# A change to a kernel

A Trainium2 kernel in raw Bass. Each change is traced through the code before it is run; then its result is given, and at the end why.

## The inputs

From the reference program:

~~~python
D_MODEL = 1024
BATCH = 1
SEQ = 256
DEPTH = 1
DEC_BATCH = 8
DEC_SEQ = 1
PAST_LEN = 2048
PAGE_SIZE = 128
N_MIXERS = 2
SSD_EXPAND = 2
SSD_INNER = SSD_EXPAND * D_MODEL
SSD_HEAD_DIM = 64
SSD_HEADS = SSD_INNER // SSD_HEAD_DIM
SSD_GROUPS = 8
SSD_HPG = SSD_HEADS // SSD_GROUPS
SSD_STATE = 128
SSD_CONV = 4
SSD_CHUNK = 128
SSD_GN = SSD_GROUPS * SSD_STATE
SSD_CONV_DIM = SSD_INNER + 2 * SSD_GN
SSD_IN_DIM = SSD_INNER + SSD_CONV_DIM + SSD_HEADS
SC_WIDTH = 3
N_EXPERTS = 32
TOP_K = 4
D_EXPERT = D_MODEL
SWIGLU_LIMIT = 7.0
SWIGLU_ALPHA = 1.702
EPS = 1e-5
kernel_name = 'hybrid_ssd_shortconv_moe_adaln_step'
~~~

The reference program's inputs, by name, type and shape:

~~~text
x_prompt: float32 [1, 256, 1024]
x_sample: float32 [8, 1, 1024]
c_prompt: float32 [1, 1024]
c_sample: float32 [8, 1024]
state_ssm: float32 [8, 32, 64, 128]
state_ssm_conv: float32 [8, 3, 4096]
state_sconv: float32 [8, 2, 1024]
ada_w: float32 [1, 1024, 6144]
ada_b: float32 [1, 6144]
norm1_w: float32 [1, 1024]
norm2_w: float32 [1, 1024]
ssd_w_in: float32 [1024, 6176]
ssd_conv_w: float32 [4, 4096]
ssd_conv_b: float32 [4096]
ssd_dt_bias: float32 [32]
ssd_A_log: float32 [32]
ssd_D: float32 [32]
ssd_norm_w: float32 [2048]
ssd_w_out: float32 [2048, 1024]
sc_w_in: float32 [1024, 3072]
sc_conv_w: float32 [3, 1024]
sc_w_out: float32 [1024, 1024]
router_w: float32 [1, 1024, 32]
router_b: float32 [1, 32]
moe_w_gate_up: float32 [1, 32, 1024, 2048]
moe_b_gate_up: float32 [1, 32, 2048]
moe_w_down: float32 [1, 32, 1024, 1024]
moe_b_down: float32 [1, 32, 1024]
final_norm_w: float32 [1024]
~~~

## The kernel

This version passes the check below. Parts that the changes do not touch are left out, as marked.

~~~python
from contextlib import ExitStack
import concourse.bass as bass
from concourse import mybir
F32 = mybir.dt.float32
I32 = mybir.dt.int32
U32 = mybir.dt.uint32
ALU = mybir.AluOpType
ACT = mybir.ActivationFunctionType
AX = mybir.AxisListType
P = 128
D = 1024
KT = D // P
NP = 256
NS = 8
NT = NP + NS
ROWS = (128, 128, NS)
INNER = 2 * D
HEADS, HD = 32, 64
GROUPS, HPG, STATE = 8, 4, 128
CONV = 4
XC = INNER // P
GC = GROUPS
NCH = XC + 2 * GC
CDIM = NCH * P
CH = 128
NSLOT = 5
NE = 32
TOPK = 4
CAP = 64
MAXPASS = -(-NT // CAP)
LIMIT = 7.0
ALPHA = 1.702
EPS = 1e-5
SEQR = 3 + NP + 4 * NS
SEQC = SEQR - 3
ADA, WIN = "ada", "win"
UNITS = [(ADA, 0), (ADA, 1), (WIN, 4096), (ADA, 2), (WIN, 5120), (ADA, 3), (WIN, 2048), (ADA, 4), (WIN, 3072),
         (ADA, 5), (WIN, 1024), (WIN, 0)]
CHUNKS = []
for _u, (_kind, _col) in enumerate(UNITS):
    if _kind == WIN:
        for _j in ((4, 5, 6, 7, 0, 1, 2, 3) if _col == D else range(8)):
            _c = _col // P + _j
            CHUNKS.append((_u, _j, "z", _c) if _c < XC else (_u, _j, "c", _c - XC))
NCONV = NCH
UNIT_A = [u for u, (k, _) in enumerate(UNITS) if k == ADA]
def build(nc, io):
    with ExitStack() as ctx:
        def sb(name, shape, dt=F32):
            return ctx.enter_context(nc.sbuf_tensor(name, shape, dt))
        def sem(name):
            return ctx.enter_context(nc.semaphore(name))
        mod_d = nc.dram_tensor("mod_d", (9, 4, D), F32, kind="Internal").ap()
        dd_d = nc.dram_tensor("dd_d", (HEADS, 2, NS), F32, kind="Internal").ap()
        acs_d = nc.dram_tensor("acs_d", (HEADS, 2, CH), F32, kind="Internal").ap()
        bc_d = nc.dram_tensor("bc_d", (P, P), F32, kind="Internal").ap()
        BIG = sb("BIG", [P, 24, D])
        XBr = sb("XBr", [P, NCH * NT])
        XT = sb("XT", [P, 3, D])
        SZr = sb("SZr", [P, XC * NT])
        U = sb("U", [P, 10496])
        def cut(base, a, n, **kw):
            v = base[:, a:a + n]
            if kw:
                (k, m), = kw.items()
                v = v.rearrange(f"p ({k} x) -> p {k} x", **{k: m})
            return v
        W = [BIG[:, 8 * i:8 * i + 8, :] for i in range(3)]
        XB = XBr[:, :].rearrange("p (c t) -> p c t", t=NT)
        SZ = SZr[:, :].rearrange("p (c t) -> p c t", t=NT)
        xn = cut(XBr, 0, 3072, t=3)
        CR = XBr[0:9, 3072:4096]
        junk = cut(XBr, 4096, 1024)
        AB = cut(SZr, 0, 1536, u=6)
        MS = cut(SZr, 1536, 1536, u=6)
        dtt = [SZr[0:HEADS, 3072 + i * NT:3072 + (i + 1) * NT] for i in range(4)]
        h1T = cut(U, 0, KT * NT, k=KT)
        RW = cut(U, 2112, 4 * SEQR, k=4)
        HT = cut(U, 3276, NCH * 24, c=NCH)
        CV = cut(U, 4044, 3 * SEQC, k=3)
        HI = U[0:24, 4908:4908 + CDIM]
        BCb = [U[:, 7980:7980 + 2048].rearrange("p (j n) -> p j n", n=P),
               U[:, 2112:2112 + 2048].rearrange("p (j n) -> p j n", n=P)]
        TT = sb("TT", [P, 4, 11, 8])
# ... lines 85 to 91 left out
        bcT = U[:, 10156:10284]
        acsT = dtt[2][:, 0:2 * CH].rearrange("p (c l) -> p c l", c=2)
        cw = sb("cw", [P, P])
        pv = sb("pv", [P, 56])
        m1 = sb("m1", [P, 2, KT, 9])
        scT = sb("scT", [P, KT, 32])
        WDT = sb("WDT", [P, KT, 32])
        DDc = WDT[:, :, :].rearrange("p k h -> p (k h)").rearrange("p (c q s) -> p c q s", c=XC, q=2)
        dd = sb("dd", [HEADS, 2, NS])
        dtok = sb("dtok", [P, 4, 32])
        acst = sb("acst", [P, 2, 32])
        dcy = sb("dcy", [P, 2, 32])
        dec1 = sb("dec1", [P, 32])
        Dbc = sb("Dbc", [P, 32])
# ... lines 106 to 111 left out
        BF = BIG[:, :, :].rearrange("p a b -> p (a b)")
        bcA = [BF[:, o:o + 4096].rearrange("p (h l) -> p h l", h=HEADS) for o in (0, 8192)]
        prevT = BF[:, 4096:6144]
        LT = [bcA[0][:, HPG * i:HPG * i + HPG, :] for i in range(GROUPS)]
# ... lines 116 to 119 left out
        SR = [v.rearrange("p (c n) -> p c n", n=P) for v in
# ... lines 121 to 126 left out
        gsel = BF[0:GROUPS, 14848:15872].rearrange("p (g l) -> p g l", g=GROUPS)
        onecol = sb("onecol", [P, 2 * GROUPS - 1])
        MB = U[:, 0:8192].rearrange("p (q u f) -> p q u f", q=2, u=4)
        n2b = U[:, 3072:4096]
# ... lines 131 to 133 left out
        BR = XBr[:, 6144:8192]
        h2T = XBr[:, 3072:5184].rearrange("p (k t) -> p k t", k=KT)
        BD = U[:, 4096:5120]
# ... lines 137 to 141 left out
        G = [U[:, 2048 + 192 * i:2240 + 192 * i].rearrange("p (t j) -> p t j", t=3) for i in range(2)]
        o = 8192
        def small(n):
            nonlocal o
            o += n
            return U[:, o - n:o]
        Gw = small(384).rearrange("p (t d j) -> p t d j", t=3, d=2)
        SwT = small(3 * P)
# ... lines 150 to 156 left out
        oh = small(4 * NE).rearrange("p (k e) -> p k e", k=4)
        pw = small(4 * NE).rearrange("p (k e) -> p k e", k=4)
        m8 = small(8)
        ixf = small(8)
        ex = small(8)
        assert o <= 10496
        ix = sb("ix", [P, 8], U32)
        iota = sb("iota", [P, 64])
        thr = sb("thr", [1, 4])
        cnt = sb("cnt", [1, 8])
        PSB = [ctx.enter_context(nc.psum_tensor(f"PS{i}", [P, 512], F32)) for i in range(6)]
        PGU = ctx.enter_context(nc.psum_tensor("PGU", [P, 2, 512], F32))
        PS = [PGU[:, 0, :], PGU[:, 1, :]] + [b[:, :] for b in PSB]
        names = """ld_x ld_c ld_par ld_hist ld_wdt ld_ab ld_hs ld_D ld_rt ld_n2 ld_bd ld_br ld_fn
        consts_pool consts_dve silu_c cT_ps scT_ok par_ps par_ok hist_ps hist_ok ada_ps ms_ok xn_ok xnT_ps h1_act
        h1_dve m1_ps m1_ok dt_ps chunk_ps chunk_evac conv_done silu_done dtTok_ps dtok_ok acs_ps acs_ok
        bcs_ok bcs_ps bcT_ok dt_t dt_e dt_u dt_l dt_ok dec_ok dd_ok s_dd s_ddl s_acs s_bcd tl_ps tl_ok s_tl s_mod s_mb
        s_scaled item_done samp_ok
        xtok_ps xtok_ok st_act diag_ok cb_ps lt_ok exp_ok mt_ok ce_ok cts_ok y_ps y_ok st_ps st_ok dcy_ok xdec_ok lastx
        hf_ps hf_ok s_hf sq_ok gn_ps gn_rt gn_rc gn_bc gn_ok pool_set ss_ok rt3_ok wo_ps h2_ok h2T_ps h2T_ok lg_ps rt_m rt_e rt_p rt_k pos_ps np_ok
        moe_ready ld_half
        gu_used gath_ps sc_ps actT_ps hgT_ps swT_ps dn_used d_bs d_guf d_G d_g d_act d_add d_t d_gw a_actT
        a_sig a_hg a_hgT a_swT a_o y_done s_out s_y ch_dve ch_act ch_pool""".split()
        S = {n: sem(n) for n in names}
        ld_w = [sem(f"ld_w{i}") for i in range(3)]
        ld_wo = [sem(f"ld_wo{i}") for i in range(2)]
        ld_bc = [sem(f"ld_bc{i}") for i in range(2)]
        ld_s = [sem(f"ld_s{i}") for i in range(NSLOT)]
        st_s = [sem(f"st_s{i}") for i in range(NSLOT)]
        ld_bcb = [sem(f"ld_bcb{i}") for i in range(2)]
        gu_ld = [sem(f"gu_ld{i}") for i in range(4)]
        dn_ld = [sem(f"dn_ld{i}") for i in range(2)]
        gu_w = io["moe_w_gate_up"]
        dn_w = io["moe_w_down"]
        state_rows = io["state_ssm"].rearrange("s h p n -> s (h p) n")
        state_out = io["new_ssm_sample"].rearrange("s h p n -> s (h p) n")
        def gu_src(e, j):
            return gu_w[0, e, 256 * j:256 * j + 256, :] if isinstance(e, int) else \
                gu_w[0, bass.ds(e, 1), 256 * j:256 * j + 256, :].rearrange("o r f -> (o r) f")
        def dn_src(e, j):
            return dn_w[0, e, 512 * j:512 * j + 512, :] if isinstance(e, int) else \
                dn_w[0, bass.ds(e, 1), 512 * j:512 * j + 512, :].rearrange("o r f -> (o r) f")
        def used(eng, u):
            if UNITS[u][0] == ADA:
                eng.wait_ge(S["ada_ps"], UNIT_A.index(u) + 1)
            else:
                eng.wait_ge(S["chunk_ps"], max(n for n, c in enumerate(CHUNKS) if c[0] == u) + 1)
        def last_bank(t, nh):
            return PS[((6, 7), (0, 1), (3, 4))[t][nh]]
        block = ctx.enter_context(nc.Block())
        @block.sync
        def _(sp):
            def wait(name, v):
                sp.wait_ge(S[name], v)
            def small_loads():
                sp.dma_start(WDT[:], io["ssd_w_in"][:, INNER + CDIM:].rearrange("(k p) h -> p k h", p=P))\
                   .then_inc(S["ld_wdt"], 16)
                with nc.allow_non_contiguous_dma(reason="one value per head"):
                    sp.dma_start(hsc[:, 0:1], io["ssd_dt_bias"].rearrange("(h o) -> h o", o=1)).then_inc(S["ld_hs"], 16)
                    sp.dma_start(hsc[:, 1:2], io["ssd_A_log"].rearrange("(h o) -> h o", o=1)).then_inc(S["ld_hs"], 16)
                sp.dma_start(Dbc[:], io["ssd_D"].rearrange("(o h) -> o h", o=1).to_broadcast([P, HEADS]))\
                   .then_inc(S["ld_D"], 16)
            sp.dma_start(XBr[0:1, 3072:4096], io["c_prompt"]).then_inc(S["ld_c"], 16)
# ... lines 220 to 222 left out
            def load_bcb(s):
                if s == 0:
                    wait("s_bcd", 16)
                if s == 1:
                    wait("silu_done", NCONV)
                if s >= 2:
                    wait("item_done", 2 * (s - 1))
                src = bass.AP(tensor=bc_d.tensor, offset=s * 2048, ap=[[0, P], [1, 2048]])
                sp.dma_start(BCb[s % 2].rearrange("p j n -> p (j n)"), src).then_inc(ld_bcb[s % 2], 16)
            def load_state(j):
                s, half = divmod(j, 2)
                if j >= NSLOT:
                    sp.wait_ge(st_s[j % NSLOT], 16 * (j // NSLOT))
                sp.dma_start(SR[j % NSLOT], state_rows[s, D * half:D * half + D, :].rearrange("(c p) n -> p c n", p=P))\
                  .then_inc(ld_s[j % NSLOT], 16)
            for u, (kind, col) in enumerate(UNITS):
# ... lines 239 to 252 left out
                if kind == ADA:
                    src = io["ada_w"][0, :, col * D:(col + 1) * D]
                else:
                    src = io["ssd_w_in"][:, col:col + D]
                first = 0
# ... lines 258 to 283 left out
            sp.dma_start(W[2], io["ssd_w_out"][0:D, :].rearrange("(k p) f -> p k f", p=P)).then_inc(ld_wo[0], 16)
            wait("y_ok", 16)
            wait("hf_ps", 4)
            sp.dma_start(W[0], io["ssd_w_out"][D:2 * D, :].rearrange("(k p) f -> p k f", p=P)).then_inc(ld_wo[1], 16)
# ... lines 288 to 293 left out
            sp.dma_start(MB[0:NS, 1, 0:3, :], mod_d[1:9, 0:3, :]).then_inc(S["s_mb"], 16)
            sp.dma_start(n2b, io["norm2_w"][0:1, :].to_broadcast([P, D])).then_inc(S["ld_n2"], 16)
            def load_gu(e, j):
                sp.dma_start(BIG[:, 4 * j:4 * j + 4, :].rearrange("p (k h) f -> p k (h f)", k=2),
                             gu_src(e, j).rearrange("(k p) f -> p k f", p=P)).then_inc(gu_ld[j], 16)
            def load_dn(e, j):
                sp.dma_start(BIG[:, 16 + 4 * j:20 + 4 * j, :],
                             dn_src(e, j).rearrange("(k p) f -> p k f", p=P)).then_inc(dn_ld[j], 16)
# ... lines 302 to 314 left out
            def load_expert(e, it):
                for j in range(4):
                    sp.wait_ge(S["gu_used"], it * 4 + (j - 3))
                    load_gu(e, j)
                for j in range(2):
                    sp.wait_ge(S["dn_used"], it * 2 + (j - 1))
                    load_dn(e, j)
# ... lines 322 to 326 left out
            for t in range(3):
                wait("y_done", t + 1)
                out = io["y_prompt"][0, P * t:P * t + P, :] if t < 2 else io["y_sample"][:, 0, :]
                sp.dma_start(out, XT[0:ROWS[t], t, :]).then_inc(S["s_y"], 16)
            wait("s_y", 48)
        @block.gpsimd
        def _(pool):
            g = nc.gpsimd
            def wait(name, v):
                pool.wait_ge(S[name], v)
# ... lines 337 to 340 left out
            g.memset(TT[:], 0.0)
            g.memset(onecol[:], 0.0)
            g.iota(iota[:], [[1, 64]], base=0, channel_multiplier=0,
                   allow_small_or_imprecise_dtypes=True)
# ... lines 345 to 349 left out
            g.affine_select(out=utri[:], in_=utri[:], pattern=[[1, P]], compare_op=ALU.is_ge, fill=0.0,
                            base=0, channel_multiplier=-1).then_inc(S["consts_pool"], 1)
            g.memset(onecol[:, GROUPS - 1:GROUPS], 1.0)
            g.dma_start(io["new_sconv_prompt"][0], zeros).then_inc(S["s_out"], 16)
            g.dma_start(io["new_sconv_sample"].rearrange("s k f -> (s k) f"),
# ... lines 355 to 365 left out
            wait("bcT_ok", 1)
            g.dma_start(bc_d, bcT).then_inc(S["s_bcd"], 16)
            wait("s_acs", 16)
            def store_state(j):
                s, half = divmod(j, 2)
                wait("item_done", j + 1)
                g.dma_start(state_out[s, D * half:D * half + D, :].rearrange("(c p) n -> p c n", p=P),
                            SR[j % NSLOT]).then_inc(st_s[j % NSLOT], 16)
            def last_sum(c):
                pool.wait_ge(ld_bc[c], 16)
                g.tensor_tensor(dcy[:, c, :], bcA[c][:, :, CH - 1], acst[:, c, :], ALU.subtract)\
                 .then_inc(S["lastx"], 1)
            def differences(q):
                c, gr = divmod(q, GROUPS)
                if q == 0:
                    wait("lastx", 1)
                if c == 1:
                    wait("y_ps", gr + 1)
                for r in range(HPG):
                    h = gr * HPG + r
                    i = g.tensor_scalar(LT[gr][:, r, :], bcA[c][:, h, :], acst[:, c, h:h + 1], 0.0,
                                        ALU.subtract, ALU.min)
                i.then_inc(S["lt_ok"], 1)
            def decayed(c):
                wait("dcy_ok", c + 1)
                for b in range(4):
                    wait("xtok_ok", 6 * c + b + 1)
                    g.tensor_tensor(xdec[c][:, 512 * b:512 * b + 512].rearrange("p (h d) -> p h d", d=HD),
                                    xdt[c][:, 512 * b:512 * b + 512].rearrange("p (h d) -> p h d", d=HD),
                                    dcy[:, c, 8 * b:8 * b + 8].unsqueeze(2).to_broadcast([P, 8, HD]), ALU.mult)\
                     .then_inc(S["xdec_ok"], 1)
            def diagonals(i):
                pool.wait_ge(st_s[1 + i], 16 * len(range(1 + i, 16, NSLOT)))
                g.tensor_tensor(diagD[i], ident[:].unsqueeze(1).to_broadcast([P, 8, P]),
                                Dcol[:, 8 * i:8 * i + 8].unsqueeze(2).to_broadcast([P, 8, P]), ALU.mult)\
                 .then_inc(S["diag_ok"], 1)
            wait("ms_ok", 6)
            for q in range(4):
                g.dma_start(mod_d[:, :, 256 * q:256 * q + 256], MS[32 * q:32 * q + 9, 2:6, :])\
                 .then_inc(S["s_mod"], 16)
            def load_acs(c):
                used(pool, 9 + c)
                src = bass.AP(tensor=acs_d.tensor, offset=c * CH, ap=[[0, P], [2 * CH, HEADS], [1, CH]])
                g.dma_start(bcA[c], src).then_inc(ld_bc[c], 16)
            load_acs(0)
            for j in range(16):
                store_state(j)
                if j == 3:
                    last_sum(0)
                if 3 <= j < 3 + GROUPS:
                    differences(j - 3)
                if j == 14:
                    load_acs(1)
                    diagonals(0)
            decayed(0)
            diagonals(1)
            last_sum(1)
            for q in range(GROUPS, 16):
                differences(q)
                if q == GROUPS + 1:
                    decayed(1)
            for r in range(NSLOT):
                pool.wait_ge(st_s[r], 16 * len(range(r, 16, NSLOT)))
            wait("y_ok", 16)
            g.memset(h2[:, 2, :], 0.0)
            g.memset(BR, 0.0).then_inc(S["ch_pool"], 1)
            wait("ch_pool", 3)
            g.dma_start(BR[0:NE, :], io["moe_b_gate_up"][0]).then_inc(S["ld_br"], 16)
            wait("gn_ps", GROUPS)
            g.dma_start(RWt[:, :, :], io["router_w"][0].rearrange("(k p) e -> p k e", p=P)).then_inc(S["ld_rt"], 16)
            g.dma_start(rb, io["router_b"][0:1, :].to_broadcast([P, NE])).then_inc(S["ld_rt"], 16)
            g.memset(posx, -1.0)
            g.memset(comb, 0.0)
# ... lines 439 to 446 left out
            g.memset(BD, 0.0).then_inc(S["ch_pool"], 1)
            g.dma_start(MB[:, 0, 1, :], io["final_norm_w"].rearrange("(o f) -> o f", o=1).to_broadcast([P, D]))\
             .then_inc(S["ld_fn"], 16)
            wait("ch_pool", 4)
# ... lines 451 to 458 left out
        def _(act):
            a = nc.scalar
            def wait(name, v):
                act.wait_ge(S[name], v)
            def link(ins, k=[0]):
                k[0] += 1
                ins.then_inc(S["ch_act"], 1)
                act.wait_ge(S["ch_act"], k[0])
# ... lines 467 to 473 left out
            def root(at, n, width=3):
                wait("ss_ok", n)
                a.activation(st[:, at:at + width], st[:, at:at + width], ACT.Sqrt, bias=st[:, 15:16], scale=1.0 / D)\
                 .then_inc(S["rt3_ok"], 1)
            root(0, 1)
# ... lines 479 to 486 left out
            for k in range(4):
                a.activation(h1T[:, k, 0:NP], PS[k // 2][:, 256 * (k % 2):256 * (k % 2) + 256], ACT.Identity,
                             bias=m1[:, 0, k, 0:1], scale=m1[:, 1, k, 0:1]).then_inc(S["h1_act"], 1)
            wait("ld_hs", 32)
            a.activation(hsc[:, 2:3], hsc[:, 1:2], ACT.Exp)
            wait("dt_t", 1)
            a.activation(dtt[1], dtt[1], ACT.Exp).then_inc(S["dt_e"], 1)
            wait("dt_u", 1)
            a.activation(dtt[3], dtt[2], ACT.Ln).then_inc(S["dt_l"], 1)
            wait("dt_ok", 1)
            a.activation(dd[:, 1, :], dtt[1][:, NP:NT], ACT.Exp).then_inc(S["dec_ok"], 1)
            def conv_silu(n):
                c = CHUNKS[n][3]
                wait("conv_done", n + 1)
                a.activation(XB[:, c, 0:NP], CV[:, n % 3, 0:NP], ACT.Silu, bias=pv[:, c:c + 1])
                a.activation(XB[:, c, NP:NT], CV[:, n % 3, 259:SEQC:4], ACT.Silu, bias=pv[:, c:c + 1])\
                 .then_inc(S["silu_done"], 1)
            def scale_states(j):
                s, half = divmod(j, 2)
                act.wait_ge(ld_s[j % NSLOT], 16 * (j // NSLOT + 1))
                if j == 0:
                    wait("s_ddl", 32)
                for c in range(8):
                    i = a.mul(SR[j % NSLOT][:, c, :], SR[j % NSLOT][:, c, :], DDc[:, 8 * half + c, 1, s:s + 1])
                i.then_inc(S["s_scaled"], 1)
            def token_rows(m):
                c, b = divmod(m, 6)
                wait("xtok_ps", m + 1)
                if b >= 4:
                    if m == 10:
                        act.wait_ge(st_s[0], 16 * len(range(0, 16, NSLOT)))
                    i = a.copy(Btok[c][:, 512 * (b - 4):512 * (b - 4) + 512], PS[m % 2])
                else:
                    for h in range(8 * b, 8 * b + 8):
                        i = a.mul(xdt[c][:, HD * h:HD * h + HD], PS[m % 2][:, HD * (h % 8):HD * (h % 8) + HD],
                                  dtok[:, c, h:h + 1])
                i.then_inc(S["xtok_ok"], 1)
            for n, (u, j, kind, c) in enumerate(CHUNKS):
                wait("chunk_ps", n + 1)
                ps = PS[n % 4][:, 0:NT]
                if kind == "z":
                    if n == NCONV:
                        wait("s_acs", 16)
                        wait("dtTok_ps", 1)
                    if n == NCONV + 4:
                        wait("s_mod", 64)
                    a.activation(SZ[:, c, :], ps, ACT.Silu).then_inc(S["chunk_evac"], 1)
                    if n > NCONV:
                        scale_states(n - NCONV - 1)
                    if n == NCONV + 15:
                        token_rows(0)
                        token_rows(1)
                else:
                    if n == 0:
                        wait("consts_dve", 1)
                        wait("s_out", 48)
                    if n >= 4:
                        wait("conv_done", n - 3)
                    a.copy(RW[:, n % 4, 3:3 + NP], ps[:, 0:NP])
                    a.copy(RW[:, n % 4, 262:SEQR:4], ps[:, NP:NT]).then_inc(S["chunk_evac"], 1)
                    if n >= 1:
                        conv_silu(n - 1)
                    if n == NCONV - 1:
                        conv_silu(n)
            scale_states(15)
            for m in range(2, 6):
                token_rows(m)
            def exp_differences(q):
                wait("lt_ok", q + 1)
                a.activation(LT[q % GROUPS], LT[q % GROUPS], ACT.Exp).then_inc(S["exp_ok"], 1)
            def exp_sums(gr):
                if gr >= 2:
                    wait("y_ps", GROUPS + gr - 1)
                a.activation(CTs[gr % 2], bcA[1][:, HPG * gr:HPG * gr + HPG, :], ACT.Exp).then_inc(S["ce_ok"], 1)
            def state_copy(gr):
                wait("st_ps", gr + 1)
                if gr == 0:
                    for r in (3, 4):
                        act.wait_ge(st_s[r], 16 * len(range(r, 16, NSLOT)))
                a.copy(prevT[:, 256 * gr:256 * gr + 256], PS[6 + gr % 2][:, 0:256]).then_inc(S["st_act"], 1)
            def square(gr):
                if gr == 0:
                    wait("samp_ok", 1)
                wait("y_ok", GROUPS + gr + 1)
                if gr >= 2:
                    wait("gn_ps", gr - 1)
                a.activation(sq[gr % 2], SZ[:, 2 * gr:2 * gr + 2, :], ACT.Square).then_inc(S["sq_ok"], 1)
            for c in range(2):
                wait("lastx", c + 1)
                a.activation(dcy[:, c, :], dcy[:, c, :], ACT.Exp).then_inc(S["dcy_ok"], 1)
                if c == 1:
                    link(a.activation(dec1[:], bcA[1][:, :, CH - 1], ACT.Exp))
                for gr in range(GROUPS):
                    if c == 1:
                        exp_sums(gr)
                    exp_differences(c * GROUPS + gr)
                    if c == 1 and gr >= 2:
                        square(gr - 2)
                if c == 0:
                    for gr in range(GROUPS):
                        state_copy(gr)
                        if gr < 6:
                            token_rows(6 + gr)
            for gr in (GROUPS - 2, GROUPS - 1):
                square(gr)
            wait("gn_ps", GROUPS)
            a.activation(gnr, PS[0][0:GROUPS, 0:NT], ACT.Sqrt, bias=st[0:GROUPS, 15:16], scale=1.0 / 256)\
             .then_inc(S["gn_rt"], 1)
            for b in range(4):
                wait("hf_ps", b + 1)
                a.copy(xdt[0][:, 512 * b:512 * b + 512], PS[2 + b % 2]).then_inc(S["hf_ok"], 1)
            act.wait_ge(S["hf_ok"], 4)
            act.dma_start(io["new_ssm_prompt"][0].rearrange("h p n -> (h p) n").rearrange("(c q) n -> q c n", q=P),
                          xdt[0].rearrange("p (c n) -> p c n", n=P)).then_inc(S["s_hf"], 16)
            def h2_columns(i, t):
                wait("h2T_ps", i + 1)
                R = ROWS[t]
                if t == 2:
                    ins = a.copy(h2T[:, :, NP:NT], PS[5][:, 0:64].rearrange("p (k r) -> p k r", k=KT))
                else:
                    for b in range(2):
                        ins = a.copy(h2T[:, 4 * b:4 * b + 4, 128 * t:128 * t + R],
                                     PS[(6, 0)[t] + b].rearrange("p (k r) -> p k r", k=4))
                ins.then_inc(S["h2T_ok"], 1)
            def exp_logits(i, t):
                R = ROWS[t]
                wait("rt_m", i + 1)
                a.activation(ex[0:R, 0:4], m8[0:R, 0:4], ACT.Exp, bias=m8[0:R, 7:8]).then_inc(S["rt_e"], 1)
            root(6, 2, 1)
            h2_columns(0, 2)
# ... lines 617 to 620 left out
            root(5, 4, 1)
            a.activation(st[:, 14:15], st[:, 15:16], ACT.Exp)
            h2_columns(2, 1)
            exp_logits(1, 0)
# ... lines 625 to 628 left out
            def expert_out(x):
                for nh in range(2):
                    i = a.copy(osb[64 * x:64 * x + 64, 512 * nh:512 * nh + 512], PS[5][64 * nh:64 * nh + 64, :])
                i.then_inc(S["a_o"], 1)
# ... lines 633 to 636 left out
            with act.Fori(0, npass * (NE // 2)) as it:
                for x in range(2):
                    f = it * 2 + x
                    act.wait_ge(S["d_g"], f + 1)
                    a.activation(sg, gg, ACT.Sigmoid, scale=ALPHA).then_inc(S["a_sig"], 1)
                    act.wait_ge(S["gath_ps"], f + 2)
                    a.copy(hg, PS[2]).then_inc(S["a_hg"], 1)
# ... lines 644 to 659 left out
        def _(pe):
            t_ = nc.tensor
            def wait(name, v):
                pe.wait_ge(S[name], v)
            def mm(out, lhsT, rhs, start=True, stop=True):
                return t_.matmul(out, lhsT, rhs, start=start, stop=stop)
            wait("consts_pool", 1)
            wait("silu_c", 1)
# ... lines 668 to 680 left out
            def loaded(u):
                pe.wait_ge(ld_w[u % 3], 16 * (u // 3 + 1))
            def ada(u):
                a = UNIT_A.index(u)
                if u == 1:
                    wait("ld_half", 16)
                else:
                    loaded(u)
                if a >= 2:
# ... lines 690 to 718 left out
            for k in range(KT):
                wait("h1_act", min(k + 1, 4))
                wait("h1_dve", max(k - 2, 1))
                i = mm(PS[7][0:32, 0:NT], WDT[:, k, :], h1T[:, k, :], k == 0, k == KT - 1)
            i.then_inc(S["dt_ps"], 1)
            n = 0
            for u, (kind, col) in enumerate(UNITS):
                if u < 2:
                    continue
                if u == 11:
                    wait("bcT_ok", 1)
                    wait("conv_done", NCONV)
                    for q in range(4):
                        i = t_.transpose(PS[4][0:88, P * q:P * q + P],
                                         TT[:, q, :, :].rearrange("p t c -> p (t c)"), ident[:])
                    i.then_inc(S["tl_ps"], 1)
                if kind == ADA:
                    ada(u)
                else:
                    loaded(u)
                    for _ in range(8):
# ... lines 740 to 747 left out
                if u == 2:
                    wait("dt_ok", 1)
                    for q in range(4):
                        i = t_.transpose(PS[4][:, 32 * q:32 * q + 32], dtt[q // 2][:, CH * (q % 2):CH * (q % 2) + CH],
                                         ident[0:32, 0:32])
                    i.then_inc(S["dtTok_ps"], 1)
# ... lines 754 to 763 left out
            def cb(q):
                c, gr = divmod(q, GROUPS)
                if q >= 2:
                    wait("mt_ok", q - 1)
                i = mm(PS[2 + q % 2][:, 0:CH], XB[:, XC + gr, CH * c:CH * c + CH],
                       XB[:, XC + GC + gr, CH * c:CH * c + CH])
                i.then_inc(S["cb_ps"], 1)
            def square_sums(gr):
                wait("sq_ok", gr + 1)
                for m in range(2):
                    i = mm(PS[0][0:GROUPS, 0:NT], onecol[:, GROUPS - 1 - gr:2 * GROUPS - 1 - gr], sq[gr % 2][:, m, :],
                           gr == 0 and m == 0, gr == GROUPS - 1 and m == 1)
                i.then_inc(S["gn_ps"], 1)
            def turn_tokens(m):
                c, b = divmod(m, 6)
                if m == 0:
                    wait("chunk_evac", 48)
                if m >= 2:
                    wait("xtok_ok", m - 1)
                first = XC if b >= 4 else 0
                for r in range(4):
                    i = t_.transpose(PS[m % 2][:, P * r:P * r + P],
                                     XB[:, first + 4 * (b % 4) + r, CH * c:CH * c + CH], ident[:])
                i.then_inc(S["xtok_ps"], 1)
            for m in range(6):
                turn_tokens(m)
            cb(0)
            for c in range(2):
                for gr in range(GROUPS):
                    q = c * GROUPS + gr
                    if q + 1 < 16:
                        cb(q + 1)
                    if c == 1:
                        wait("st_act", gr + 1)
                    if q in (0, 4):
                        wait("diag_ok", q // 4 + 1)
                    if q == 0:
                        wait("tl_ok", 1)
                    if q >= 2:
                        wait("y_ok", q - 1)
                    for pair in range(2):
                        cc = 2 * gr + pair
                        mm(PS[4 + q % 2][:, CH * pair:CH * pair + CH], diagD[cc // 8][:, cc % 8, :],
                           XB[:, cc, CH * c:CH * c + CH], pair == 0, False)
                    wait("mt_ok", q + 1)
                    if c == 1:
                        wait("cts_ok", gr + 1)
                    if gr == 0:
                        wait("xtok_ok", 6 * c + 6)
                    for pair in range(2):
                        for r in (2 * pair, 2 * pair + 1):
                            h = HPG * gr + r
                            out = PS[4 + q % 2][64 * (r % 2):64 * (r % 2) + 64, CH * pair:CH * pair + CH]
                            i = mm(out, xdt[c][:, HD * h:HD * h + HD], LT[gr][:, r, :], False, c == 0 and pair == 1)
                            if c == 1:
                                i = mm(out, prevT[:, HD * h:HD * h + HD], CTs[gr % 2][:, r, :], False, pair == 1)
                    i.then_inc(S["y_ps"], 1)
                    if gr % 2 == 0:
                        wait("xdec_ok", 4 * c + gr // 2 + 1)
                    if q == 0:
                        wait("samp_ok", 1)
                    if q >= 10:
                        wait("st_ok", q - 9)
                    elif q >= 2:
                        wait("st_act", q - 1)
                    mm(PS[6 + q % 2][:, 0:256], Btok[c][:, P * gr:P * gr + P], xdec[c][:, 256 * gr:256 * gr + 256])\
                        .then_inc(S["st_ps"], 1)
                    if q < 6:
                        turn_tokens(6 + q)
                    if c == 1 and gr >= 2:
                        square_sums(gr - 2)
            for gr in (GROUPS - 2, GROUPS - 1):
                square_sums(gr)
            wait("st_ok", GROUPS)
            for b in range(4):
                if b >= 2:
                    wait("hf_ok", b - 1)
                for m in range(4):
                    i = t_.transpose(PS[2 + b % 2][:, P * m:P * m + P],
                                     prevT[:, 512 * b + P * m:512 * b + P * m + P], ident[:])
                i.then_inc(S["hf_ps"], 1)
            def group_scale(gr):
                if gr >= 3:
                    wait("gn_ok", gr - 2)
                mm(PS[5 + gr % 3][:, 0:NT], gsel[:, gr, :], gnr).then_inc(S["gn_bc"], 1)
            wait("gn_rc", 1)
            for gr in range(3):
                group_scale(gr)
            wait("hf_ok", 4)
            def project(k, t):
                w = W[2] if k < 8 else W[0]
                for nh in range(2):
                    ins = mm(PS[2 * t + nh], SZ[:, k, CH * t:CH * t + CH], w[:, k % 8, 512 * nh:512 * nh + 512],
                             k == 0, k == XC - 1)
                if k == XC - 1:
                    ins.then_inc(S["wo_ps"], 1)
            def project_samples(half):
                w = W[2] if half == 0 else W[0]
                for k8 in range(8):
                    k = 8 * half + k8
                    for q in range(4):
                        i = t_.matmul(PS[4][32 * q:32 * q + NS, 0:256], SZ[:, k, NP:NT], w[:, k8, 256 * q:256 * q + 256],
                                      start=(k == 0), stop=(k == XC - 1), tile_position=(0, 32 * q))
                i.then_inc(S["wo_ps"], 1)
            def h2_turn(i, t):
                R = ROWS[t]
                wait("h2_ok", i + 1)
                for k in range(KT):
                    if i == 2 and k == KT // 2:
                        wait("h2_ok", 4)
                    out = PS[5][:, 8 * k:8 * k + 8] if t == 2 else PS[(6, 0)[t] + k // 4][:, P * (k % 4):P * (k % 4) + R]
                    ins = t_.transpose(out, h2[0:R, t, P * k:P * k + P], ident[0:R, 0:R])
                ins.then_inc(S["h2T_ps"], 1)
            def logits(i, t):
                R = ROWS[t]
                wait("h2T_ok", i + 1)
                if i == 2:
                    wait("rt_m", 1)
                for k in range(KT):
                    ins = mm(PS[(5, 4, 4)[t]][0:R, 32 * t:32 * t + 32], h2T[:, k, CH * t:CH * t + R], RWt[:, k, :],
                             k == 0, k == KT - 1)
                ins.then_inc(S["lg_ps"], 1)
# ... lines 886 to 900 left out
            for nh in range(2):
                for k in range(8, XC):
                    i = mm(PS[2 + nh], SZ[:, k, CH:2 * CH], W[0][:, k - 8, 512 * nh:512 * nh + 512], False, k == XC - 1)
                    if nh == 1 and k == 11:
                        wait("ld_rt", 32)
# ... lines 906 to 912 left out
            for t in range(3):
                R = ROWS[t]
# ... lines 915 to 917 left out
            for t in range(3):
                R = ROWS[t]
# ... lines 920 to 924 left out
            def gather(x):
                for t in range(3):
                    for hf in range(2):
                        i = mm(PS[2][64 * hf:64 * hf + 64, :], G[x][:, t, :], h2[:, t, 512 * hf:512 * hf + 512],
                               t == 0, t == 2)
                i.then_inc(S["gath_ps"], 1)
            def turn_rows():
                for c in range(4):
                    i = t_.transpose(PS[3][:, P * c:P * c + P], hg[:, P * c:P * c + P], ident[:])
                i.then_inc(S["hgT_ps"], 1)
            def scatter(it, t):
                pe.wait_ge(S["d_add"], it * 3 + (t + 1))
                for nh in range(2):
                    i = mm(PS[6 + nh], SwT[:, P * t:P * t + P], osb[:, 512 * nh:512 * nh + 512])
                i.then_inc(S["sc_ps"], 1)
# ... lines 940 to 946 left out
            with pe.Fori(0, npass * (NE // 2)) as it:
                for x in range(2):
# ... lines 949 to 968 left out
                    if x == 0:
                        pe.wait_ge(S["a_o"], it * 2 + 1)
                        scatter(it, 0)
                    else:
                        scatter(it, 2)
                    pe.wait_ge(S["d_act"], f + 1)
# ... lines 975 to 1008 left out
        def _(dve):
            v = nc.vector
            def wait(name, val):
                dve.wait_ge(S[name], val)
            k_ = [0]
            def link(ins):
                k_[0] += 1
                ins.then_inc(S["ch_dve"], 1)
                dve.wait_ge(S["ch_dve"], k_[0])
# ... lines 1018 to 1021 left out
            def rstd(x, at, jk, n):
                for t in range(3):
                    R = ROWS[t]
                    i = v.tensor_tensor_reduce(jk[0:R, :], x[0:R, t, :], x[0:R, t, :], 1.0, 0.0, ALU.mult, ALU.add,
                                               st[0:R, at + t:at + t + 1])
                    if t < 2:
                        link(i)
                i.then_inc(S["ss_ok"], 1)
                wait("rt3_ok", n)
                link(v.reciprocal(st[:, at:at + 3], st[:, at:at + 3]))
# ... lines 1032 to 1034 left out
            for t in range(3):
                R = ROWS[t]
# ... lines 1037 to 1039 left out
            def mod_rows(a):
                if a == 0:
                    wait("ld_ab", 64)
                wait("ada_ps", a + 1)
                v.tensor_tensor(MS[:, a, :], PS[5 + 2 * (a % 2)][:, 0:256], AB[:, a, :], ALU.add)\
                 .then_inc(S["ms_ok"], 1)
# ... lines 1046 to 1054 left out
            link(v.tensor_scalar(m1[:, 1, :, :], m1[:, 1, :, :], 1.0, None, ALU.add))
            v.tensor_tensor(m1[:, 1, :, :], m1[:, 1, :, :], pv[:, 32:40].unsqueeze(2).to_broadcast([P, KT, 9]),
                            ALU.mult).then_inc(S["m1_ok"], 1)
            dve.wait_ge(S["m1_ok"], 1)
# ... lines 1059 to 1067 left out
            link(v.tensor_scalar(dtt[0], PS[7][0:32, 0:NT], hsc[:, 0:1], None, ALU.add))
            v.scalar_tensor_tensor(dtt[1], dtt[0], -1.0, dtt[0], ALU.mult, ALU.min).then_inc(S["dt_t"], 1)
            wait("dt_e", 1)
            v.tensor_scalar(dtt[2], dtt[1], 1.0, None, ALU.add).then_inc(S["dt_u"], 1)
# ... lines 1072 to 1090 left out
            wait("hist_ok", 1)
            for n in range(NCONV):
                u, j, _, c = CHUNKS[n]
                if n in (8, 16, 24):
# ... lines 1095 to 1114 left out
                if n == 17:
                    wait("acs_ps", 1)
                    v.tensor_copy(acst[:].rearrange("p a b -> p (a b)"), PS[6][:, 0:64])
                    v.tensor_copy(acsT, PS[6][0:32, 128:384].rearrange("p (c l) -> p c l", c=2))\
                     .then_inc(S["acs_ok"], 1)
# ... lines 1120 to 1126 left out
            mod_rows(5)
            wait("silu_done", NCONV)
            wait("s_ddl", 32)
            link(v.tensor_tensor(xdtS[:], XB[:, 0:XC, NP:NT], DDc[:, :, 0, :], ALU.mult))
            wait("m1_ok", 1)
            junkp = [PS[6], PS[7]]
            for j in range(16):
# ... lines 1134 to 1149 left out
                if j == 10:
                    wait("tl_ps", 1)
                    v.tensor_copy(TLs.rearrange("p u f -> p (u f)"), PS[4][0:88, :]).then_inc(S["tl_ok"], 1)
            link(v.tensor_tensor(xdtS[:], XB[:, 0:XC, NP:NT], Dcol[:].unsqueeze(2).to_broadcast([P, XC, NS]), ALU.mult))
            link(v.tensor_tensor(yS[:], yS[:], xdtS[:], ALU.add))
            wait("chunk_evac", 48)
            v.tensor_tensor(SZ[:, :, NP:NT], yS[:], SZ[:, :, NP:NT], ALU.mult).then_inc(S["samp_ok"], 1)
            def y_rows(q):
                c, gr = divmod(q, GROUPS)
                wait("y_ps", q + 1)
                z = SZ[:, 2 * gr:2 * gr + 2, CH * c:CH * c + CH]
                v.tensor_tensor(z, PS[4 + q % 2][:, 0:256].rearrange("p (m l) -> p m l", m=2), z, ALU.mult)\
                 .then_inc(S["y_ok"], 1)
            def state_after(q):
                gr = q - GROUPS
                wait("st_ps", q + 1)
                pr = prevT[:, 256 * gr:256 * gr + 256]
                p3 = pr.rearrange("p (h d) -> p h d", d=HD)
                link(v.tensor_tensor(p3, p3, dec1[:, HPG * gr:HPG * gr + HPG].unsqueeze(2)
                                     .to_broadcast([P, HPG, HD]), ALU.mult))
                v.tensor_tensor(pr, pr, PS[6 + q % 2][:, 0:256], ALU.add).then_inc(S["st_ok"], 1)
            for c in range(2):
                for gr in range(GROUPS):
                    q = c * GROUPS + gr
                    wait("cb_ps", q + 1)
                    link(v.tensor_tensor(CBm[q % 2], PS[2 + q % 2][:, 0:CH], utri[:], ALU.mult))
                    wait("exp_ok", q + 1)
                    v.tensor_tensor(LT[gr], LT[gr], CBm[q % 2].unsqueeze(1).to_broadcast([P, HPG, CH]),
                                    ALU.mult).then_inc(S["mt_ok"], 1)
                    if c == 1:
                        wait("ce_ok", gr + 1)
                        v.tensor_tensor(CTs[gr % 2], CTs[gr % 2],
                                        XB[:, XC + GC + gr, CH:2 * CH].unsqueeze(1).to_broadcast([P, HPG, CH]),
                                        ALU.mult).then_inc(S["cts_ok"], 1)
                    if q >= 1:
                        y_rows(q - 1)
# ... lines 1186 to 1188 left out
            state_after(15)
            v.tensor_copy(gsel, ident[0:GROUPS, 0:GROUPS].unsqueeze(2).to_broadcast([GROUPS, GROUPS, P]))
            wait("gn_rt", 1)
            v.reciprocal(gnr, gnr).then_inc(S["gn_rc"], 1)
            dve.wait_ge(S["y_ok"], 16)
            for gr in range(GROUPS):
                wait("gn_bc", gr + 1)
# ... lines 1196 to 1204 left out
            def mix(i, t):
                R = ROWS[t]
                q = t // 2
                wait("wo_ps", i + 2)
                if t == 2:
# ... lines 1210 to 1213 left out
                    link(v.tensor_tensor(XT[0:NS, 2, :], XT[0:NS, 2, :], scr[0:NS, :], ALU.add))
                else:
                    for nh in range(2):
                        ins = v.tensor_tensor(PS[2 * t + nh], PS[2 * t + nh], MB[:, 0, 0, 512 * nh:512 * nh + 512],
# ... lines 1218 to 1230 left out
            def route(i, t):
                R = ROWS[t]
# ... lines 1233 to 1277 left out
            for t in range(3):
                R = ROWS[t]
                i = v.tensor_tensor(mask[0:R, t, :], mask[0:R, t, :], PS[6][0:R, 32 * t:32 * t + 32], ALU.mult)
            link(i)
            def places(p_):
                for t in range(3):
                    R = ROWS[t]
                    ins = v.tensor_scalar(posx[0:R, NE * p_:NE * p_ + NE, t], mask[0:R, t, :], -1.0 - CAP * p_, None,
                                          ALU.add)
                link(ins)
            places(0)
            def gather_matrix(x, i):
                return v.tensor_tensor(G[x], iota[:].unsqueeze(1).to_broadcast([P, 3, CAP]),
                                       posx[:, bass.ds(i, 1), :].rearrange("p o t -> p (o t)").unsqueeze(2)
                                       .to_broadcast([P, 3, CAP]), ALU.is_equal)
            def bias_select(x, e):
                return v.tensor_copy(bsel[x], eye[:, bass.ds(e, 1)].to_broadcast([P, 64]))
# ... lines 1295 to 1311 left out
            def adds(it, t):
                dve.wait_ge(S["sc_ps"], it * 3 + (t + 1))
                R = ROWS[t]
                for nh in range(2):
                    y = acc[0:R, t, 512 * nh:512 * nh + 512]
                    i = v.tensor_tensor(y, y, PS[6 + nh][0:R, :], ALU.add)
                i.then_inc(S["d_add"], 1)
            with dve.Fori(0, npass) as ps:
                with dve.Fori(0, NE // 2) as pair:
                    it = ps * (NE // 2) + pair
                    for x in range(2):
                        f = it * 2 + x
                        gather_matrix(1 - x, f + 1).then_inc(S["d_G"], 1)
                        dve.wait_ge(S["gu_used"], f * 4 + 4)
                        v.tensor_scalar(gg, flat[:, 0::2], LIMIT, None, ALU.min).then_inc(S["d_g"], 1)
                        v.tensor_scalar(uu, flat[:, 1::2], -LIMIT, LIMIT, ALU.max, ALU.min)\
                         .then_inc(S["d_guf"], 1)
# ... lines 1329 to 1341 left out
            def y_rows_out(t):
                R = ROWS[t]
                wait("rt3_ok", 5 + t)
                link(v.reciprocal(st[0:R, 8 + t:9 + t], st[0:R, 8 + t:9 + t]))
                v.scalar_tensor_tensor(XT[0:R, t, :], acc[0:R, t, :], st[0:R, 8 + t:9 + t], MB[0:R, 0, 1, :],
                                       ALU.mult, ALU.mult).then_inc(S["y_done"], 1)
            wait("ld_fn", 48)
            dve.wait_ge(S["d_add"], npass * (3 * NE // 2) + 1)
            for t in range(3):
                R = ROWS[t]
                link(v.tensor_tensor(acc[0:R, t, :], acc[0:R, t, :], MB[0:R, t // 2, 3, :], ALU.mult))
                link(v.tensor_tensor(acc[0:R, t, :], acc[0:R, t, :], XT[0:R, t, :], ALU.add))
            for t in range(3):
                R = ROWS[t]
# ... lines 1356 to 1366 left out
_UNUSED = ("sc_w_in", "sc_conv_w", "sc_w_out")
_OUTS = [("y_prompt", (1, NP, D)), ("y_sample", (NS, 1, D)), ("new_ssm_prompt", (1, HEADS, HD, STATE)),
# ... lines 1369 to 1371 left out
def kernel(**inputs):
# ... lines 1373 to 1378 left out
    for name, x in inputs.items():
# ... lines 1380 to 1383 left out
        io[name] = nc.dram_tensor(f"in_{name}", x.shape, _mybir.dt.from_np(x.dtype), kind="ExternalInput").ap()
    for name, shape in _OUTS:
        io[name] = nc.dram_tensor(f"out_{name}", shape, _mybir.dt.float32, kind="ExternalOutput").ap()
# ... lines 1387 to 1390 left out
~~~

## The check

Each version is built for the chip and then run in the instruction-level simulator with its race detector on. The run must end, and the outputs must be finite and agree with the reference within bounds. A version can fail by a data race, a semaphore race, a deadlock, NaN or inf, wrong values, a read of memory that it has not written, or a refusal by the build. The simulator fills memory that was never written with NaN and refuses most reads of bytes that still belong to an earlier tile.

## Change 1, to the kernel above

~~~diff
--- before.py
+++ after.py
@@ -172,7 +172,7 @@
         h1_dve m1_ps m1_ok dt_ps chunk_ps chunk_evac conv_done silu_done dtTok_ps dtok_ok acs_ps acs_ok
         bcs_ok bcs_ps bcT_ok dt_t dt_e dt_u dt_l dt_ok dec_ok dd_ok s_dd s_ddl s_acs s_bcd tl_ps tl_ok s_tl s_mod s_mb
         s_scaled item_done samp_ok
-        xtok_ps xtok_ok st_act diag_ok cb_ps lt_ok exp_ok mt_ok ce_ok cts_ok y_ps y_ok st_ps st_ok dcy_ok xdec_ok lastx
+        xtok_ps xtok_ok st_act diag_ok cb_ps lt_sub lt_ok exp_ok mt_ok ce_ok cts_ok y_ps y_ok st_ps st_ok dcy_ok xdec_ok lastx
         hf_ps hf_ok s_hf sq_ok gn_ps gn_rt gn_rc gn_bc gn_ok pool_set ss_ok rt3_ok wo_ps h2_ok h2T_ps h2T_ok lg_ps rt_m rt_e rt_p rt_k pos_ps np_ok
         moe_ready ld_half
         gu_used gath_ps sc_ps actT_ps hgT_ps swT_ps dn_used d_bs d_guf d_G d_g d_act d_add d_t d_gw a_actT
@@ -381,11 +381,12 @@
                     wait("lastx", 1)
                 if c == 1:
                     wait("y_ps", gr + 1)
-                for r in range(HPG):
-                    h = gr * HPG + r
-                    i = g.tensor_scalar(LT[gr][:, r, :], bcA[c][:, h, :], acst[:, c, h:h + 1], 0.0,
-                                        ALU.subtract, ALU.min)
-                i.then_inc(S["lt_ok"], 1)
+                heads = slice(HPG * gr, HPG * gr + HPG)
+                g.tensor_tensor(LT[gr], bcA[c][:, heads, :], acst[:, c, heads].unsqueeze(2).to_broadcast([P, HPG, CH]),
+                                ALU.subtract).then_inc(S["lt_sub"], 1)
+                wait("lt_sub", q + 1)
+                g.tensor_tensor(LT[gr], LT[gr], onecol[:, 0:1].unsqueeze(2).to_broadcast([P, HPG, CH]), ALU.min)\
+                 .then_inc(S["lt_ok"], 1)
             def decayed(c):
                 wait("dcy_ok", c + 1)
                 for b in range(4):
@@ -409,15 +410,17 @@
                 g.dma_start(bcA[c], src).then_inc(ld_bc[c], 16)
             load_acs(0)
             for j in range(16):
+                if j == 15:
+                    decayed(0)
                 store_state(j)
                 if j == 3:
                     last_sum(0)
                 if 3 <= j < 3 + GROUPS:
                     differences(j - 3)
+                if j == 12:
+                    diagonals(0)
                 if j == 14:
                     load_acs(1)
-                    diagonals(0)
-            decayed(0)
             diagonals(1)
             last_sum(1)
             for q in range(GROUPS, 16):
@@ -521,6 +524,12 @@
                         i = a.mul(xdt[c][:, HD * h:HD * h + HD], PS[m % 2][:, HD * (h % 8):HD * (h % 8) + HD],
                                   dtok[:, c, h:h + 1])
                 i.then_inc(S["xtok_ok"], 1)
+            def exp_differences(q):
+                wait("lt_ok", q + 1)
+                a.activation(LT[q % GROUPS], LT[q % GROUPS], ACT.Exp).then_inc(S["exp_ok"], 1)
+            def exp_decay(c):
+                wait("lastx", c + 1)
+                a.activation(dcy[:, c, :], dcy[:, c, :], ACT.Exp).then_inc(S["dcy_ok"], 1)
             for n, (u, j, kind, c) in enumerate(CHUNKS):
                 wait("chunk_ps", n + 1)
                 ps = PS[n % 4][:, 0:NT]
@@ -531,6 +540,10 @@
                     if n == NCONV + 4:
                         wait("s_mod", 64)
                     a.activation(SZ[:, c, :], ps, ACT.Silu).then_inc(S["chunk_evac"], 1)
+                    if n == NCONV + 15:
+                        exp_decay(0)
+                        exp_differences(0)
+                        exp_differences(1)
                     if n > NCONV:
                         scale_states(n - NCONV - 1)
                     if n == NCONV + 15:
@@ -551,9 +564,6 @@
             scale_states(15)
             for m in range(2, 6):
                 token_rows(m)
-            def exp_differences(q):
-                wait("lt_ok", q + 1)
-                a.activation(LT[q % GROUPS], LT[q % GROUPS], ACT.Exp).then_inc(S["exp_ok"], 1)
             def exp_sums(gr):
                 if gr >= 2:
                     wait("y_ps", GROUPS + gr - 1)
@@ -572,21 +582,23 @@
                     wait("gn_ps", gr - 1)
                 a.activation(sq[gr % 2], SZ[:, 2 * gr:2 * gr + 2, :], ACT.Square).then_inc(S["sq_ok"], 1)
             for c in range(2):
-                wait("lastx", c + 1)
-                a.activation(dcy[:, c, :], dcy[:, c, :], ACT.Exp).then_inc(S["dcy_ok"], 1)
                 if c == 1:
+                    exp_decay(1)
                     link(a.activation(dec1[:], bcA[1][:, :, CH - 1], ACT.Exp))
                 for gr in range(GROUPS):
                     if c == 1:
                         exp_sums(gr)
-                    exp_differences(c * GROUPS + gr)
+                    if c == 1 or gr >= 2:
+                        exp_differences(c * GROUPS + gr)
                     if c == 1 and gr >= 2:
                         square(gr - 2)
                 if c == 0:
+                    token_rows(6)
+                    token_rows(7)
                     for gr in range(GROUPS):
                         state_copy(gr)
-                        if gr < 6:
-                            token_rows(6 + gr)
+                        if gr < 4:
+                            token_rows(8 + gr)
             for gr in (GROUPS - 2, GROUPS - 1):
                 square(gr)
             wait("gn_ps", GROUPS)
@@ -787,6 +799,8 @@
                 i.then_inc(S["xtok_ps"], 1)
             for m in range(6):
                 turn_tokens(m)
+            for m in (6, 7):
+                turn_tokens(m)
             cb(0)
             for c in range(2):
                 for gr in range(GROUPS):
@@ -828,8 +842,8 @@
                         wait("st_act", q - 1)
                     mm(PS[6 + q % 2][:, 0:256], Btok[c][:, P * gr:P * gr + P], xdec[c][:, 256 * gr:256 * gr + 256])\
                         .then_inc(S["st_ps"], 1)
-                    if q < 6:
-                        turn_tokens(6 + q)
+                    if q < 4:
+                        turn_tokens(8 + q)
                     if c == 1 and gr >= 2:
                         square_sums(gr - 2)
             for gr in (GROUPS - 2, GROUPS - 1):
~~~

### Trace

1. The hunks, in order.
- Names: semaphore `lt_sub` is added.
- Pool `differences`: four `tensor_scalar` instructions become a `tensor_tensor` subtract and a `tensor_tensor` min on `LT[gr]`, reading `bcA[c]`, `acst` and `onecol[:, 0:1]`.
- Pool loop: `decayed(0)` moves ahead of `store_state(15)`, and `diagonals(0)` moves from j=14 to j=12.
- ACT: `exp_differences` is defined earlier and `exp_decay` is new. At n = NCONV+15, `exp_decay(0)` and exps 0 and 1 precede `scale_states(14)`.
- ACT tail: the c=0 loop exps groups 2 to 7, then runs `token_rows(6)` and `(7)`, then state copies with rows 8 to 11.
- PE: `turn_tokens(6)` and `(7)` run before `cb(0)`. The loop turns 8 to 11 at q = 0 to 3.

2. Operands of `differences`. `LT[gr]` is `[P, 4, 128]`. `bcA[c][:, heads, :]` has the same shape, and `acst[:, c, heads].unsqueeze(2)` is `[P,4,1]`, broadcast to `[P,4,128]`. `onecol[:, 0:1].unsqueeze(2)` is `[P,1,1]`, and both unit dims broadcast. All operands are SBUF, so the rule that GpSimd cannot reach PSUM is not touched.

3. Is `onecol[:, 0:1]` zero? Its shape is `[P, 15]`. `g.memset(onecol[:], 0.0)` clears it, and the later memset writes only column 7, `GROUPS - 1:GROUPS`. Column 0 stays 0.0, so `min(x, 0)` matches the old second operation.
 Order of that read: the zero memset precedes the Pool instruction that raises `consts_pool`. PE waits on it before the `ada` work that raises `ada_ps`. DVE `mod_rows` waits `ada_ps` and raises `ms_ok`, and Pool has `wait("ms_ok", 6)` before its loop. The read is ordered by semaphores.

4. In place on one engine: the Trainium skill (GPSIMD Engine Reference) says consecutive Pool instructions are not a barrier between cores. Here the subtract raises `lt_sub` and `wait("lt_sub", q + 1)` precedes the min. Pool runs q = 0..7 at j = 3..10, then 8..15. The values are 1, 8 and 16 for q = 0, 7 and 15, with one incrementer and no skipped value. The min then raises `lt_ok`, so ACT sees both writes.

5. Does the subtract destroy a source too early? For c=0, `LT[gr]` is exactly `bcA[0]` heads 4gr to 4gr+3, so it is the same elements in place. `last_sum(0)` reads column 127 of all heads and raises `lastx`, and q=0 waits `lastx` 1. For c=1 the source is `bcA[1]`, and `LT[gr]` is reused after `wait("y_ps", gr + 1)`. That increment sits on the last matmul that reads it. These orders hold.

6. ACT at n = NCONV+15: can its new waits block a producer? ACT has already passed `scale_states(13)`. Load 13 waits `st_s[3]` at 32, so store 8 is complete and Pool has issued it. Since j=8 comes after j=3 and j=4, `last_sum(0)` and differences 0 and 1 are already issued by Pool. `lastx` 1 and `lt_ok` 1 and 2 therefore arrive without anything later from ACT, and no cycle forms. `scale_states(14)` only starts later.
 `exp_decay(0)` writes `dcy[:, 0, :]` after `lastx` 1, and `decayed(0)` reads it after `dcy_ok` 1. `exp_decay(1)` still precedes the c=1 work and waits `lastx` 2.

7. `decayed(0)` before `store_state(15)`. It waits `xtok_ok` 1 to 4. ACT reaches `token_rows(3)` after `scale_states(15)`, which needs load 15. That load needs `st_s[0]` at 48, the stores of items 0, 5 and 10. Store 15 is not in the chain, and neither is anything in Pool after j=14. No deadlock.
 What does the move lose? Previously the write of `xdec[0]` followed `item_done` 16; now it follows only 15. Item 15 (s=7) still reads `BCb[1]` and slot 0. The address of `xdec` is in lines left out. Slot 0 is tied to `Btok[1]` by the `m == 10` wait. Whether `xdec[0]` shares with `BCb[1]` cannot be read.

8. `diagonals(0)` at j=12 waits `st_s[1]` at 16 * 3 = 48. Items 1, 6 and 11 use slot 1, and store 11 is issued at j=11, so the wait can be met. Load 16 does not exist, so the slot is dead. The writer of `Dcol` is left out. The guard falls from `item_done` 15 to 13, and DVE uses `Dcol` only after its item loop in the printed lines. `diag_ok` still goes 1 then 2, with `diagonals(1)` after the loop for slot 2 (items 2, 7, 12).

9. PE `turn_tokens(6)` waits `xtok_ok` 5 and writes PS[0], last read by `token_rows(4)`. `turn_tokens(7)` waits 6 and writes PS[1], last read by `token_rows(5)`. Both are raised by ACT right after `scale_states(15)`, with no need of `cb(0)`.
 In the loop, q=0 turns 8 and waits `xtok_ok` 7, from `token_rows(6)`. ACT reaches that after exp 7, which needs `lt_ok` 8 from Pool at j=10. q=1 waits 8, also before any state copy. q=2 turns 10 and waits 9, after `state_copy(0)`, which needs `st_ps` 1 from q=0. q=3 turns 11 and waits 10, after `state_copy(1)`, from q=1. Each dependence points backwards.

10. The tail: rows 8, 9, 10 and 11 follow state copies 0, 1, 2 and 3, giving 12 increments in the same order. `token_rows(10)` waits `st_s[0]` at 64, store 15, issued by Pool after `decayed(0)`, whose inputs end at `xtok_ok` 4. At q=8 PE needs `xtok_ok` 12, which ACT reaches from `st_ps` 4. `diag_ok` 2 at q=4 needs Pool past `store_state(15)` and `load_acs(1)`, neither of which depends on PE's q loop. The order closes.

11. What lies under `xdt[1]`? `token_rows(6)` and `(7)` write `xdt[1][:, 0:1024]`. Before, `state_copy(0)` stood in front, with `st_ps` 1 (behind `samp_ok` 1) and slots 3 and 4 stored. Now the printed guards are `lt_ok` 8, giving `item_done` 11, and `xtok_ps` 7. If `xdt[1]` lay over `BCb` or slot memory, the samples' last items would still be reading it. Slots 3 and 4 are taken by `prevT`, 1 and 2 by the diagonals, and 0 by `Btok[1]`, as the waits show, which speaks against a slot. `BCb` remains open. The address lines are left out, so this stays a risk.

12. Other banks. Early exps touch SBUF only. `cb(0)` on PS[2] still follows `chunk_evac` 48. PS[6] and PS[7] keep `samp_ok` before the first `st_ps` matmul. PS[0] for `square_sums` begins at c=1, gr=2, after `xtok_ok` 12 was waited at gr=0.

13. Weighing. Every count closes, no cycle appears, and the new Pool operands are legal and written. The riskiest accesses are the earlier writes of `xdt[1]` and `xdec[0]`, whose addresses are unseen; a data race there is the main alternative. For the printed code, the riskiest new access is the in-place min, closed by `wait("lt_sub", q + 1)`. The forecast is a pass, with reserve for the hidden layout.

Verdict before the run: it passes the check (chance of passing: 66 in 100).

### Result

The version was refused by the build.

~~~text
AssertionError: tensor_tensor on nc.gpsimd: min with in0 dt.float32, in1 dt.float32 and out dt.float32 has no Pool-engine datapath: with a floating-point out the Pool engine runs only pow, or add, subtract and mult on floating-point inputs (neuron-cc: NCC_IBIR766 "the Pool engine only supports pow/add/subtract/mult for float TensorTensor", or NCC_IXCG966 / NCC_IXCG083 when in0 is a 32- or 64-bit integer); use nc.vector.tensor_tensor
  line 1401, in kernel: build(nc, io)
  line 332, in build: @block.gpsimd
  line 419, in _: differences(j - 3)
  line 388, in differences: g.tensor_tensor(LT[gr], LT[gr], onecol[:, 0:1].unsqueeze(2).to_broadcast([P, HPG, CH]), ALU.min)\
~~~

## Trying a fix

The build refuses a Pool `tensor_tensor` whose op is min with in0, in1 and out all float32. With a floating-point out, it says, that form runs only pow, add, subtract and mult. Line 388 is the second instruction of the new `differences`, reached from line 419 at j = 3, that is q = 0. The change turned the four `tensor_scalar` instructions carrying `ALU.subtract, ALU.min` into two `tensor_tensor` instructions, and the min half set off the refusal. The repair can clamp at 0.0 on Pool in an accepted form. The kernel before the change built with min in a Pool `tensor_scalar`, so an immediate 0.0 serves, over all four heads at once. The message's `nc.vector` would move work into another queue. The other printed Pool `tensor_tensor` operations are subtract or mult, so none needs mending.

~~~diff
--- before.py
+++ after.py
@@ -386,6 +386,5 @@
                                 ALU.subtract).then_inc(S["lt_sub"], 1)
                 wait("lt_sub", q + 1)
-                g.tensor_tensor(LT[gr], LT[gr], onecol[:, 0:1].unsqueeze(2).to_broadcast([P, HPG, CH]), ALU.min)\
-                 .then_inc(S["lt_ok"], 1)
+                g.tensor_scalar(LT[gr], LT[gr], 0.0, None, ALU.min).then_inc(S["lt_ok"], 1)
             def decayed(c):
                 wait("dcy_ok", c + 1)
~~~

The clamp becomes a Pool `tensor_scalar` with the immediate 0.0, and the subtract stays an allowed `tensor_tensor`. `wait("lt_sub", q + 1)` still separates the two, and `lt_ok` still rises once per group, so values and counts hold. The patch adds no operand. The remaining risk is what the refusal hid: the earlier writes of `xdt[1]` and `xdec[0]`, whose addresses are not printed, could race with the sample items. A pass is more likely than that. Chance of passing: 77 in 100.

The patched version passed the check.

The run confirms that an immediate 0.0 clamp in a Pool `tensor_scalar` builds and that the whole version passes with the race detector on; it was not run on a chip. The patch cures the fault and keeps two instructions per group, giving up only the `onecol` operand. The run did not test the clamp, the merged subtract or the moved `xdt[1]` and `xdec[0]` writes apart from one another. No other printed Pool line needs mending.

## Why change 1 failed

The deciding rule comes from the message: an operation's support depends on the instruction and on the dtype. For a floating-point output, Pool `tensor_tensor` has a short list of operations, and minimum is not on it. Before the change these lines were protected because minimum was the second operation of a `tensor_scalar`, a different instruction that this rule does not name.

On a chip. The build refuses this version, so no program exists and nothing reaches a chip.

The trace in hindsight. Step 2 stopped short. It checked shapes and memory and closed with "All operands are SBUF, so the rule that GpSimd cannot reach PSUM is not touched", without asking whether the instruction supports `ALU.min` for float32 on Pool. Step 13 built on it: "the new Pool operands are legal". The diff shows the warning sign: `min` moves from the second operation of `tensor_scalar` to the sole operation of `tensor_tensor`, while the other printed Pool `tensor_tensor` calls use subtract or mult.

The patched version keeps the subtract and the `lt_sub` wait of steps 4 and 5, and the moves of steps 6 to 12, and it passed. The data race on `xdt[1]` or `xdec[0]` that steps 7 and 11 left open was not reported. The reading of `onecol` in step 3 is not tested, since the patched version no longer makes it.

To carry over. When a fused Pool `tensor_scalar` is split into `tensor_tensor` instructions, check each ALU operation against what Pool supports for that instruction and dtype, not only shapes and memory: with floating-point inputs and a float out, `min` is refused while `subtract` and `mult` are accepted.
